# Transposing the first half of each mixed-form normalisation with 16-bit DMA transposes instead of TensorE

A Trainium2 kernel in Tile, reviewed for correctness before it was run.

## The reference

~~~python
import jax, jax.numpy as jnp
from jax import lax
import numpy as np
D_MODEL = 2048
BATCH = 1
SEQ = 256
DEPTH = 1
N_MEM = 256
EPS = 1e-5
D_MIX = D_MODEL
D_A = D_MIX // 2
D_B = D_MIX - D_A
CHUNK = 128
A_GROUPS = 8
A_GROUP_DIM = D_A // A_GROUPS
HEAD_DIM = 64
B_Q_HEADS = D_B // HEAD_DIM
B_KV_HEADS = 2
B_GROUP = B_Q_HEADS // B_KV_HEADS
WINDOW = 128
BLOCK = 128
X_HEADS = 4
X_HEAD_DIM = D_MODEL // X_HEADS
D_FF = 5632
IN_COLS = 2 * D_A + D_B + 2 * B_KV_HEADS * HEAD_DIM
NEG = -1e30
kernel_name = "hybrid_sgu_swa_sink_macaron_layer"
def rmsnorm(x, g):
    xf = x.astype(jnp.float32)
    y = xf * lax.rsqrt(jnp.mean(xf * xf, axis=-1, keepdims=True) + EPS)
    return (y * g.astype(jnp.float32)).astype(x.dtype)
def swiglu(x, w_gate, w_up, w_down):
    return (jax.nn.silu(x @ w_gate) * (x @ w_up)) @ w_down
def spatial_gating(z_uv, g_v, w_s, b_s):
    b, s, _ = z_uv.shape
    z = jax.nn.gelu(z_uv, approximate=False)
    u, v = z[..., :D_A], z[..., D_A:]
    v = rmsnorm(v, g_v)
    v = v.reshape(b, s // CHUNK, CHUNK, A_GROUPS, A_GROUP_DIM)
    causal = jnp.tril(jnp.ones((CHUNK, CHUNK), dtype=bool))
    ws = jnp.where(causal[None], w_s, jnp.zeros_like(w_s))
    sv = jnp.einsum('gts,bnsgc->bntgc', ws, v) + jnp.transpose(b_s)[None, None, :, :, None]
    return u * sv.reshape(b, s, D_A)
def window_attention_sinks(q, k, v, sinks):
    b, s, _ = q.shape
    nb = s // BLOCK
    q = q.reshape(b, nb, BLOCK, B_KV_HEADS, B_GROUP, HEAD_DIM)
    k = k.reshape(b, nb, BLOCK, B_KV_HEADS, HEAD_DIM)
    v = v.reshape(b, nb, BLOCK, B_KV_HEADS, HEAD_DIM)
    pad = ((0, 0), (1, 0), (0, 0), (0, 0), (0, 0))
    kk = jnp.concatenate([jnp.pad(k, pad)[:, :-1], k], axis=2)
    vv = jnp.concatenate([jnp.pad(v, pad)[:, :-1], v], axis=2)
    scores = jnp.einsum('bnqkgd,bnskd->bnkgqs', q, kk,
                        preferred_element_type=jnp.float32) * (HEAD_DIM ** -0.5)
    qpos = jnp.arange(BLOCK)[:, None] + BLOCK
    kpos = jnp.arange(2 * BLOCK)[None, :]
    diff = qpos - kpos
    band = (diff >= 0) & (diff < WINDOW)
    first = (jnp.arange(nb)[:, None, None] == 0) & (kpos[None] < BLOCK)
    mask = band[None] & ~first
    scores = jnp.where(mask[None, :, None, None], scores, NEG)
    sink = jnp.broadcast_to(
        sinks.astype(jnp.float32).reshape(1, 1, B_KV_HEADS, B_GROUP, 1, 1),
        scores.shape[:-1] + (1,))
    probs = jax.nn.softmax(jnp.concatenate([scores, sink], axis=-1), axis=-1)[..., :-1]
    out = jnp.einsum('bnkgqs,bnskd->bnqkgd', probs.astype(vv.dtype), vv)
    return out.reshape(b, s, D_B)
def cross_attention(hn, memn, w_q, w_kv, w_o):
    b, s, _ = hn.shape
    m = memn.shape[1]
    q = (hn @ w_q).reshape(b, s, X_HEADS, X_HEAD_DIM)
    kv = memn @ w_kv
    k = kv[..., :D_MODEL].reshape(b, m, X_HEADS, X_HEAD_DIM)
    v = kv[..., D_MODEL:].reshape(b, m, X_HEADS, X_HEAD_DIM)
    scores = jnp.einsum('bshd,bmhd->bhsm', q, k,
                        preferred_element_type=jnp.float32) * (X_HEAD_DIM ** -0.5)
    probs = jax.nn.softmax(scores, axis=-1).astype(v.dtype)
    out = jnp.einsum('bhsm,bmhd->bshd', probs, v).reshape(b, s, D_MODEL)
    return out @ w_o
def setup_inputs(seed: int = 0) -> dict:
    key = jax.random.key(seed)
    ks = jax.random.split(key, 32)
    L, D, F = DEPTH, D_MODEL, D_FF
    def nrm(k, shape, scale):
        return jax.random.normal(k, shape, dtype=jnp.float32) * scale
    def gain(k, shape):
        return 1.0 + 0.05 * jax.random.normal(k, shape, dtype=jnp.float32)
    return {
        "x": nrm(ks[0], (BATCH, SEQ, D), 1.0),
        "mem": nrm(ks[1], (BATCH, N_MEM, D), 1.0),
        "g_ffn1": gain(ks[2], (L, D)),
        "w1_gate": nrm(ks[3], (L, D, F), D ** -0.5),
        "w1_up": nrm(ks[4], (L, D, F), D ** -0.5),
        "w1_down": nrm(ks[5], (L, F, D), F ** -0.5),
        "g_mix": gain(ks[6], (L, D)),
        "w_in": nrm(ks[7], (L, D, IN_COLS), D ** -0.5),
        "g_v": gain(ks[8], (L, D_A)),
        "w_s": nrm(ks[9], (L, A_GROUPS, CHUNK, CHUNK), 0.5 * CHUNK ** -0.5),
        "b_s": 1.0 + 0.1 * jax.random.normal(ks[10], (L, A_GROUPS, CHUNK), dtype=jnp.float32),
        "sinks": nrm(ks[11], (L, B_Q_HEADS), 0.5),
        "g_a_out": gain(ks[12], (L, D_A)),
        "g_b_out": gain(ks[13], (L, D_B)),
        "w_out": nrm(ks[14], (L, D_MIX, D), D_MIX ** -0.5),
        "g_x": gain(ks[15], (L, D)),
        "g_mem": gain(ks[16], (L, D)),
        "w_xq": nrm(ks[17], (L, D, D), D ** -0.5),
        "w_xkv": nrm(ks[18], (L, D, 2 * D), D ** -0.5),
        "w_xo": nrm(ks[19], (L, D, D), D ** -0.5),
        "g_ffn2": gain(ks[20], (L, D)),
        "w2_gate": nrm(ks[21], (L, D, F), D ** -0.5),
        "w2_up": nrm(ks[22], (L, D, F), D ** -0.5),
        "w2_down": nrm(ks[23], (L, F, D), F ** -0.5),
        "g_final": gain(ks[24], (D,)),
    }
def reference(x, mem, g_ffn1, w1_gate, w1_up, w1_down, g_mix, w_in, g_v, w_s, b_s,
              sinks, g_a_out, g_b_out, w_out, g_x, g_mem, w_xq, w_xkv, w_xo,
              g_ffn2, w2_gate, w2_up, w2_down, g_final):
    o_q = 2 * D_A
    o_k = o_q + D_B
    o_v = o_k + B_KV_HEADS * HEAD_DIM
    h = x
    for l in range(DEPTH):
        h = h + 0.5 * swiglu(rmsnorm(h, g_ffn1[l]), w1_gate[l], w1_up[l], w1_down[l])
        z = rmsnorm(h, g_mix[l]) @ w_in[l]
        y_a = spatial_gating(z[..., :o_q], g_v[l], w_s[l], b_s[l])
        y_b = window_attention_sinks(z[..., o_q:o_k], z[..., o_k:o_v], z[..., o_v:], sinks[l])
        y = jnp.concatenate([rmsnorm(y_a, g_a_out[l]), rmsnorm(y_b, g_b_out[l])], axis=-1)
        h = h + y @ w_out[l]
        h = h + cross_attention(rmsnorm(h, g_x[l]), rmsnorm(mem, g_mem[l]),
                                w_xq[l], w_xkv[l], w_xo[l])
        h = h + 0.5 * swiglu(rmsnorm(h, g_ffn2[l]), w2_gate[l], w2_up[l], w2_down[l])
    return rmsnorm(h, g_final)
_drawn_inputs = setup_inputs
def setup_inputs(seed=0):
    import zlib
    import numpy as np
    out = dict(_drawn_inputs(seed))
    spreads = {}
    factors = {'g_v': 7.448, 'sinks': 4.316, 'g_x': 8.0, 'g_mem': 8.0, 'g_ffn2': 3.952}
    for name, (base, spread) in spreads.items():
        noise = np.random.default_rng([zlib.crc32(name.encode()), seed]).standard_normal(out[name].shape)
        drawn = base * np.exp(spread * noise) if base else spread * noise
        out[name] = __import__('jax').numpy.asarray(drawn.astype(out[name].dtype))
    for name, factor in factors.items():
        out[name] = (out[name] * factor).astype(out[name].dtype)
    return out
~~~

## The kernel before

This version passed the check below.

Parts that the change does not touch are left out, as marked.

~~~python
from contextlib import ExitStack
import concourse.bass as bass
import concourse.tile as tile
from concourse import mybir
from concourse.masks import make_identity
from concourse._compat import with_exitstack
F32 = mybir.dt.float32
F32R = mybir.dt.float32r
U16 = mybir.dt.uint16
AF = mybir.ActivationFunctionType
ALU = mybir.AluOpType
AX = mybir.AxisListType
P = 128
T = 256
TB = 2
D = 2048
DA = 1024
EPS = 1e-5
WARM = 11
NEG = -1e30
NG = D // 512
PINNED = {mybir.EngineType.PE}
G_FFN1, G_MIX, G_X, G_MEM, G_FFN2, G_Y, B_S = 0, 16, 32, 48, 64, 80, 96
N_SMALL = 104
# ... lines 25 to 47 left out
):
    nc = tc.nc
    ctx.enter_context(tc.manual_schedule(engines=PINNED))
    const = ctx.enter_context(tc.tile_pool(name="const", bufs=1))
    stream = ctx.enter_context(tc.tile_pool(name="stream", bufs=2))
    fp = ctx.enter_context(tc.tile_pool(name="fp", bufs=14))
    mid = ctx.enter_context(tc.tile_pool(name="mid", bufs=12))
    tmp = ctx.enter_context(tc.tile_pool(name="tmp", bufs=6))
    tiny = ctx.enter_context(tc.tile_pool(name="tiny", bufs=4))
    acc = ctx.enter_context(tc.tile_pool(name="acc", bufs=4, space=bass.MemoryType.PSUM))
    trp = ctx.enter_context(tc.tile_pool(name="trp", bufs=4, space=bass.MemoryType.PSUM))
# ... lines 59 to 62 left out
    def m4(s):
        return mid.tile([P, 1024], F32, tag="m4", name=nm(s))
    def s2(s):
        return tmp.tile([P, 512], F32, tag="s2", name=nm(s))
    def bank(s):
        return trp.tile([P, 512], F32, tag="tr", name=nm(s))
    sm = const.tile([P, N_SMALL], F32, name="sm")
    nc.scalar.dma_start(sm, small)
    ones = const.tile([P, P], F32, name="ones")
    nc.vector.memset(ones, 1.0)
    def silu_table():
        t = tiny.tile([P, 1], F32, tag="warmed", name=nm("warmed"))
# ... lines 75 to 79 left out
    ident = const.tile([P, P], F32, name="ident")
    make_identity(nc, ident)
    snk = const.tile([P, 16], F32, name="snk")
    nc.gpsimd.dma_start(snk, sinks.to_broadcast([P, 16]))
    mhalf = const.tile([P, 2], F32, name="mhalf")
    nc.gpsimd.memset(mhalf, -0.5)
    band = const.tile([P, 256], F32, name="band")
    nc.gpsimd.memset(band, 0.0)
    nc.gpsimd.affine_select(
        out=band[:, :P], in_=band[:, :P], compare_op=ALU.is_gt, fill=NEG,
        base=0, pattern=[[1, P]], channel_multiplier=-1,
    )
    nc.gpsimd.affine_select(
        out=band[:, P:], in_=band[:, P:], compare_op=ALU.is_ge, fill=NEG,
        base=0, pattern=[[-1, P]], channel_multiplier=1,
    )
    h = const.tile([P, TB, D], F32, name="h")
    def rstd_of(parts, n, width, nt=TB):
        ss = tiny.tile([P, nt], F32, tag="ss", name=nm("ss"))
        if n > 1:
            nc.vector.tensor_reduce(out=ss, in_=parts, axis=AX.X, op=ALU.add)
        else:
            ss = parts.rearrange("p t n -> p (t n)")
        ms = tiny.tile([P, nt], F32, tag="ms", name=nm("ms"))
        nc.vector.tensor_scalar(ms, ss, 1.0 / width, EPS, op0=ALU.mult, op1=ALU.add)
        rs = tiny.tile([P, nt], F32, tag="rs", name=nm("rs"), bufs=8)
        nc.gpsimd.tensor_tensor(rs, ms, mhalf[:, :nt], ALU.pow)
        return rs
    def square_into(parts_ap, src, width):
        junk = s2("junk")
        nc.scalar.activation(junk[:, :width], src, AF.Square, accum_out=parts_ap)
    def split_scaled(hi, lo, src, g):
        nc.scalar.activation(hi, src, AF.Copy, scale=g)
        nc.vector.scalar_tensor_tensor(
            out=lo, in0=src, scalar=g, in1=hi.bitcast(F32), op0=ALU.mult, op1=ALU.subtract
        )
    def split(hi, lo, src):
        nc.scalar.copy(hi, src)
        nc.vector.tensor_tensor(lo, src, hi.bitcast(F32), ALU.subtract)
    def products(o, passes):
        for i, (a, b) in enumerate(passes):
            nc.tensor.matmul(o, a, b, start=i == 0, stop=i == len(passes) - 1)
    BASE = {
        "N": ("A11", "A21", "A12", "A22"),
        "C": ("A11", "A12", "A21", "A22"),
        "S": ("A21", "A11", "A22", "A12"),
        "D": ("A21", "A11", "A22", "A12"),
    }
    SUMS = {"N": (), "C": ("S3", "S5"), "S": ("S3", "S1", "S2", "S4"), "D": ("S3", "S1", "S2", "S4")}
    shared = []
    def form(s):
        return [fp.tile([P, 4, P], F32R, tag=t, name=nm(s + t)) for t in ("fh", "fl")]
    class Pair:
        def __init__(self, s, kind, base=None):
            self.kind = kind
            self.base = base or form(s)
            if kind in "SD":
                self.sums = form(s)
                if kind == "D":
                    self.more = [
                        const.tile([P, 2, P], F32R, tag="more" + t, name=nm(s + "more")) for t in "hl"
                    ]
            elif kind == "C":
                if not shared:
                    shared.append(form(s))
                    self.sums = [t[:, :2, :] for t in shared[0]]
                else:
                    self.sums = [t[:, 2:, :] for t in shared.pop()]
        def __getitem__(self, key):
            name, kind = key
            names, part = BASE[self.kind], self.base
            if name not in names:
                names, part = SUMS[self.kind], self.sums
# ... lines 153 to 155 left out
            return part[0][:, i, :], part[1][:, i, :]
    def fill(s, p, raw):
        f = s2(s + "f").rearrange("p (k t) -> p k t", k=4)
        if p.kind == "C":
            f = f[:, :2, :]
            nc.vector.tensor_tensor(f, raw[:, 0:2, :], raw[:, 2:4, :], ALU.subtract)
        elif p.kind in "SD":
            nc.vector.tensor_tensor(
                f[:, 0:2, :], raw[:, 0:1, :].to_broadcast([P, 2, P]), raw[:, 1:3, :], ALU.subtract
            )
        split(p.base[0], p.base[1], raw)
        if p.kind in "SD":
            nc.vector.tensor_tensor(f[:, 2, :], raw[:, 1, :], f[:, 1, :], ALU.subtract)
            nc.vector.tensor_tensor(f[:, 3, :], raw[:, 3, :], f[:, 2, :], ALU.subtract)
        if p.kind != "N":
            split(p.sums[0], p.sums[1], f)
        if p.kind == "D":
            d = s2(s + "d")[:, :256].rearrange("p (k t) -> p k t", k=2)
            nc.vector.tensor_tensor(d, raw[:, 1::2, :], raw[:, 0::2, :], ALU.subtract)
            split(p.more[0], p.more[1], d)
    def laid(kind, k, tb):
        return BASE[kind].index(f"A{tb + 1}{k + 1}")
    def transposed(s, kind, src):
        ps = bank(s).rearrange("p (k t) -> p k t", k=4)
        for k in range(2):
            for tb in range(TB):
                nc.tensor.transpose(ps[:, laid(kind, k, tb), :], src(tb, k), ident)
        return ps
    def row_tile(kind, v, k):
        return v[:, k::2, :] if kind == "C" else v[:, 2 * k:2 * k + 2, :]
    def pair_from_rows(s, kind, src, gcol):
        ps = transposed(s, kind, src)
        p = Pair(s, kind)
        if kind != "N":
            raw = s2(s + "r").rearrange("p (k t) -> p k t", k=4)
        for k in range(2):
            g = sm[:, gcol + k:gcol + k + 1]
            if kind == "N":
                hi, lo = [row_tile("N", t, k) for t in p.base]
                split_scaled(hi, lo, row_tile("N", ps, k), g)
            else:
                nc.scalar.activation(row_tile(kind, raw, k), row_tile(kind, ps, k), AF.Copy, scale=g)
        if kind != "N":
            fill(s, p, raw)
        return p
    def rows_of(srcT, i):
        return srcT[i * T:(i + 1) * T, :].rearrange("(k p) t -> p k t", p=P)
    def row_loaded(p, raw, i, k, gcol):
        c = gcol + 2 * i + k
        hi, lo = [row_tile("N", t, k) for t in p.base]
        split_scaled(hi, lo, raw[:, k, :].rearrange("p (b t) -> p b t", b=2), sm[:, c:c + 1])
    def load_blocks(s, kind, srcT, i):
        raw = s2(s + "r").rearrange("p (k t) -> p k t", k=4)
        src = rows_of(srcT, i)
        for tb in range(TB):
            a, b = laid(kind, 0, tb), laid(kind, 1, tb)
            nc.gpsimd.dma_start(raw[:, a:b + 1:b - a, :], src[:, :, tb * P:(tb + 1) * P])
        return raw
    def pair_normalized(s, kind, raw, i, gcol, by_token):
        turned = 1 if kind == "S" else 0
        for k in range(2):
            c = gcol + 2 * i + k
            o = row_tile(kind, raw, k)
            nc.vector.scalar_tensor_tensor(
                out=o, in0=o, scalar=sm[:, c:c + 1], in1=by_token[:, turned:turned + 2, :],
                op0=ALU.mult, op1=ALU.mult,
            )
        p = Pair(s, kind)
        fill(s, p, raw)
        return p
    SLOT = {"B12": 0, "B11": 1, "B22": 2, "B21": 3}
    PRODUCTS = {
        "N": (
# ... lines 229 to 249 left out
    def load(s, w, kind, pieces, between):
        raw = stream.tile([P, 4, 512], F32, tag="raw", name=nm(s + "w"), bufs=3)
        wh = stream.tile([P, 4, 512], F32R, tag="wh", name=nm(s + "wh"))
        wl = stream.tile([P, 4, 512], F32R, tag="wl", name=nm(s + "wl"))
        b = {name: (wh[:, i, :], wl[:, i, :]) for name, i in SLOT.items()}
        if kind == "S":
            nc.sync.dma_start(raw, w)
            t = stream.tile([P, 4, 512], F32, tag="t", name=nm(s + "t"), bufs=1)
            nc.vector.tensor_tensor(
# ... lines 259 to 263 left out
            for i, names in enumerate((("T1", "T3"), ("T2", "T4"))):
                th, tl = [
                    stream.tile([P, 2, 512], F32R, tag=f"{n}{i}", name=nm(s + n), bufs=1)
# ... lines 267 to 271 left out
        elif pieces:
            for n, i in enumerate(pieces):
                between(n)
                nc.sync.dma_start(raw[:, i, :], w[:, i, :])
                split(wh[:, i, :], wl[:, i, :], raw[:, i, :])
        else:
            nc.sync.dma_start(raw, w)
            split(wh, wl, raw)
        return b
    chunks_done = {}
    class Unit:
# ... lines 283 to 311 left out
        def passes(self, kind, p, b, by_bank):
# ... lines 313 to 320 left out
            for name, *terms in order:
                if name not in self.banks:
                    pool, tag = (trp, "tr") if name in self.late else (acc, "acc")
                    self.banks[name] = pool.tile([P, 512], F32, tag=tag, name=nm(self.s + name))
# ... lines 325 to 342 left out
    ends = [None]
    def side_add(gen):
        side.append([now[0], gen])
    def side_run(item):
# ... lines 347 to 362 left out
    def until(done):
        while not done():
            side_run(side[0])
    def have(pairs, i):
        until(lambda: pairs[i] is not None)
        return pairs[i]
    pending = []
    later = []
# ... lines 371 to 405 left out
    BLOCKS = (("P2", 0, 0), ("Q3", 0, 1), ("R", 1, 1), ("Q4", 1, 0))
    def unit(s, w, cb, pairs, late, beside=None, alone=()):
        u = Unit(s, "N" * 8, alone=alone)
        for i in range(8):
            push(
                u, i, w[i, cb], lambda i=i: have(pairs, i),
                (lambda: late({(tb, j): u[name] for name, tb, j in BLOCKS})) if i == 7 else None,
                beside=beside,
            )
    def narrow_unit(s, w, pairs, late, beside):
        ps = []
        for c in range(2):
            raw = stream.tile([P, 8, 256], F32, tag="raw", name=nm(s + "w"), bufs=3)
            wh = stream.tile([P, 8, 256], F32R, tag="wh", name=nm(s + "wh"))
            wl = stream.tile([P, 8, 256], F32R, tag="wl", name=nm(s + "wl"))
            nc.sync.dma_start(raw, w[c, 0])
            split(wh, wl, raw)
            beside(c)
            def run(c=c, wh=wh, wl=wl):
                if c == 0:
                    ps.extend(acc.tile([P, 512], F32, tag="acc", name=nm(s)) for _ in range(TB))
                for k in range(8):
                    p = have(pairs, (c * 8 + k) // 2)
                    side_step()
                    for tb in range(TB):
                        hi, lo = p[f"A{tb + 1}{k % 2 + 1}", "N"]
                        for i, (x, y) in enumerate(((hi, wh), (lo, wh), (hi, wl))):
                            nc.tensor.matmul(
                                ps[tb][:, :256], x, y[:, k, :],
# ... lines 435 to 437 left out
    KINDS = "DCSCSCSC"
    FEWER, MORE = "CCSCSCSC", "SCSCSCSC"
    ORDER = ((0, 1, 2, 3, 4, 5, 6, 7), (0, 1, 3, 2, 4, 5, 6, 7))
    KINDS_M = "CCSCSCSC"
    KINDS_MIX = "CCCSCCSC"
    KINDS_X = "CCCSCSCC"
    KINDS_O = "NNNSNSNN"
    HALVES_O = ("NNNNNSNN", "NNNSNSNN")
    LATE_O = ("P1", "Q5", "Q6", "Q7")
    KINDS_D = "NNSNSNSN" + "NSNSNSN" + "NNSNSNN"
    def seven_early(u, got):
        for name in ("p1", "v", "z"):
            got[name] = s2(u.s + name)
        nc.scalar.copy(got["p1"], u["P1"])
        nc.vector.tensor_tensor(got["v"], u["Q6"], got["p1"], ALU.subtract)
        nc.vector.tensor_tensor(got["z"], u["Q7"], got["v"], ALU.add)
    def seven_late(u, got, dst):
        p1, v, z = got["p1"], got["v"], got["z"]
        nc.vector.tensor_tensor(dst(0, 0), u["P2"], p1, ALU.add)
        nc.vector.tensor_tensor(dst(1, 1), u["Q5"], z, ALU.add)
        nc.vector.tensor_tensor(v, u["Q5"], v, ALU.add)
        nc.vector.tensor_tensor(dst(0, 1), u["Q3"], v, ALU.add)
        nc.vector.tensor_tensor(dst(1, 0), u["Q4"], z, ALU.subtract)
    def seven_unit(s, kinds, w, cb, pairs, dst, late=None, beside=None, alone=(), order=range(8)):
        kinds = "".join(kinds[i] for i in order)
        u = Unit(s, kinds, alone=alone, sparse=True)
        got = {}
        def end():
            if dst is None:
                at = {(0, 0): got["p1"], (1, 1): s2(s), (0, 1): got["v"], (1, 0): got["z"]}
                seven_late(u, got, lambda tb, j: at[tb, j])
                late(at)
                return
            seven_late(u, got, dst)
            if late is not None:
                late()
        for i in range(8):
            push(
                u, i, w[order[i], cb], lambda i=i: have(pairs, order[i]),
                lambda i=i: (i == kinds.rindex("S") and seven_early(u, got), i == 7 and end()),
                beside=beside,
            )
    def adds(s, c, j0, on_block=None):
        def hb(tb, j):
            return h[:, tb, (j0 + j) * 512:(j0 + j + 1) * 512]
        def add(into, src, tb, j, op=ALU.add):
            nc.vector.scalar_tensor_tensor(
                out=into, in0=src, scalar=c, in1=hb(tb, j), op0=ALU.mult, op1=op
            )
        def early(u):
            p1, v, z = s2(s + "p1"), s2(s + "v"), s2(s + "z")
            nc.scalar.activation(p1, u["P1"], AF.Copy, scale=c)
            nc.vector.scalar_tensor_tensor(
                out=v, in0=u["Q6"], scalar=c, in1=p1, op0=ALU.mult, op1=ALU.subtract
# ... lines 492 to 498 left out
                nc.vector.tensor_tensor(hb(0, 0), hb(0, 0), p1, ALU.add)
                nc.vector.tensor_tensor(hb(0, 1), hb(0, 1), v, ALU.add)
                nc.vector.tensor_tensor(hb(1, 1), hb(1, 1), z, ALU.add)
                nc.vector.tensor_tensor(hb(1, 0), hb(1, 0), z, ALU.subtract)
            if on_block is None:
                later.append((2, rest))
            else:
                later.append((0, rest))
        def late(u, blocks=range(TB)):
            for name, tb, j in BLOCKS:
                if tb in blocks:
                    add(hb(tb, j), u[name], tb, j)
                    if on_block is not None:
                        on_block(j0 + j, tb)
        return early, late
    def added_unit(s, w, cb, pairs, on_block):
        kinds = HALVES_O[cb]
        u = Unit(s, kinds, LATE_O, clear=True)
        early, end = adds(s, 1.0, 2 * cb, on_block)
        last = len(kinds) - 1
        for i in range(len(kinds)):
            push(
                u, i, w[i, cb],
                lambda i=i: (have(pairs, 7 if i == kinds.index("S") else i), pairs[i])[1],
                lambda i=i: early(u) if i == kinds.rindex("S") else end(u) if i == last else None,
            )
    def ffn(s, get, rs, wgu, wd, on_block, first=None, on_token_block=None):
        acts = [None] * 22
        pairs = [None] * 22
        def rows_done(c, rows_):
            turned_ = m4(s + "a").bitcast(U16).rearrange("p (b c t) -> p b c t", b=TB, c=8)
            def turned(tb):
                w = s2(s + "w").bitcast(U16)
                nc.scalar.copy(
                    w.rearrange("p (h c) -> p h c", h=2),
                    rows_[tb].bitcast(U16).rearrange("p (c h) -> p h c", h=2),
                )
                nc.sync.dma_start_transpose(turned_[:, tb], w)
                for q in range(2):
                    acts[2 * c + q] = turned_
            for tb in range(TB):
                later.append((tb, lambda tb=tb: turned(tb)))
        def joined(i):
            turned_ = have(acts, i).rearrange("p b (h c) t -> p b c t h", h=2)
            raw = s2(s + "r")
            words = raw.bitcast(U16).rearrange("p (i t h) -> p i t h", i=4, h=2)
            q = 2 * (i % 2)
            for tb in range(TB):
                j, k = laid(KINDS_D[i], 0, tb), laid(KINDS_D[i], 1, tb)
                nc.scalar.copy(words[:, j:k + 1:k - j], turned_[:, tb, q:q + 2])
            return raw.rearrange("p (i t) -> p i t", i=4)
        def gated(up, sg, r, tb):
            nc.scalar.activation(
                sg[1], sg[0], AF.Silu, scale=1.0 if r is None else r[:, tb:tb + 1]
            )
            if r is None:
                nc.vector.tensor_tensor(sg[1], up, sg[1], ALU.mult)
            else:
                nc.vector.scalar_tensor_tensor(
                    out=sg[1], in0=up, scalar=r[:, tb:tb + 1], in1=sg[1], op0=ALU.mult, op1=ALU.mult
                )
        def inner(i):
            if pairs[i] is None:
                raw = joined(i)
                pairs[i] = Pair(s + "a", KINDS_D[i])
                fill(s + "a", pairs[i], raw)
        def gu_unit(c):
            got = {}
            def late(u):
                r = rs()
                c22 = s2(s + "u")
                at = {(0, 0): got["p1"], (1, 1): c22, (0, 1): got["v"], (1, 0): got["z"]}
                seven_late(u, got, lambda tb, j: at[tb, j])
                gated(at[0, 1], (at[0, 0], at[0, 0]), r, 0)
                gated(c22, (at[1, 0], at[1, 0]), r, 1)
                rows_done(c, (at[0, 0], at[1, 0]))
# ... lines 575 to 590 left out
        def plain_gu_unit(c):
# ... lines 592 to 594 left out
            def late():
                r = rs0()
                sg = [s2(s + "sg") for _ in range(TB)]
                for tb, (g, up) in enumerate((("P2", "Q3"), ("Q4", "R"))):
                    gated(u[up], (u[g], sg[tb]), r, tb)
                rows_done(c, sg)
            pieces = {0: (1, 0, 3, 2), 1: (1, 3, 0, 2)}
            for i in range(8):
                push(
                    u, i, wgu[i, c], lambda i=i: have(pairs_, i), late if i == 7 else None,
                    pieces=pieces.get(i), beside=prep, before=before,
                )
# ... lines 607 to 615 left out
        for n, idx in enumerate(turns):
# ... lines 617 to 620 left out
            for q, i in enumerate(idx):
                at += 1
                def ahead(q, at=at, kinds=kinds):
                    inner(seq[min(at, len(seq) - 1)])
                    todo = [j for j in seq[at + 1:at + 7] if pairs[j] is None]
                    if kinds[q] == "N" and todo:
                        inner(todo[0])
# ... lines 628 to 633 left out
                push(
                    u, q, wd[i, half], lambda i=i: (inner(i), pairs[i])[1],
                    lambda q=q, u=u, early=early, late=late, kinds=kinds, ending=ending:
                        (q == kinds.rindex("S") and early(u),
                         q == len(kinds) - 1 and ending is None and late(u)),
                    beside=ahead, ending=ending,
                )
    def next_norm(s, gcol, kinds="NNNNNNNN"):
        mixed = "S" in kinds
        parts = tiny.tile([P, TB, NG], F32, tag="parts", name=nm("parts"))
        pairs = [None] * 8
        done = [0] * NG
        st = {}
        def on_block(j, tb):
            square_into(parts[:, tb, j:j + 1], h[:, tb, j * 512:(j + 1) * 512], 512)
            done[j] += 1
            if not mixed:
                if done[j] == TB:
                    make(j, lambda tb, c: h[:, tb, c:c + P])
            elif j < 2:
                if done[0] + done[1] == 2 * TB:
                    st["est"] = rstd_of(parts[:, :, :2], 2, 1024)
                    def first():
                        yield 1
                        for i in range(2):
                            scaled(i)
                    side_add(first())
            elif done[j] == TB:
                scaled(j)
        def scaled(j):
            r = m4(s + "s").rearrange("p (b c) -> p b c", b=TB)
            for tb in range(TB):
                nc.scalar.activation(
                    r[:, tb], h[:, tb, j * 512:(j + 1) * 512], AF.Copy, scale=st["est"][:, tb:tb + 1]
                )
            make(j, lambda tb, c: r[:, tb, c - j * 512:c - j * 512 + P])
        def make(j, src):
            def work():
                for i in (2 * j, 2 * j + 1):
                    yield 4 if i % 2 == 0 and mixed else 1
                    pairs[i] = pair_from_rows(
                        s, kinds[i], lambda tb, k: src(tb, (2 * i + k) * P), gcol + 2 * i
                    )
            side_add(work())
        def rs():
            if "rs" not in st:
                st["rs"] = rstd_left(parts, st["est"]) if mixed else rstd_of(parts, NG, D)
            return st["rs"]
        return pairs, on_block, rs
    def rstd_left(parts, est):
        ss = tiny.tile([P, TB], F32, tag="ss", name=nm("ss"))
        nc.vector.tensor_reduce(out=ss, in_=parts, axis=AX.X, op=ALU.add)
        ms = tiny.tile([P, TB], F32, tag="ms", name=nm("ms"))
        nc.vector.tensor_scalar(ms, ss, 1.0 / D, EPS, op0=ALU.mult, op1=ALU.add)
        nc.vector.tensor_tensor(ms, ms, est, ALU.mult)
        nc.vector.tensor_tensor(ms, ms, est, ALU.mult)
        rs = tiny.tile([P, TB], F32, tag="rs", name=nm("rs"), bufs=8)
        nc.gpsimd.tensor_tensor(rs, ms, mhalf, ALU.pow)
        return rs
    n0 = []
    n1 = [None] * 8
    parts1 = tiny.tile([P, TB, NG], F32, tag="parts", name=nm("parts"))
    rs1 = []
    quad = []
    ahead = []
    def first_pairs(i, piece=None):
        if i % 2 == 0 and not piece:
            quad[:] = [
                mid.tile([P, 2, 4, P], F32R, tag="m4", name=nm("n0" + t)) for t in ("h", "l")
            ]
        if not piece:
            n0.append(Pair("n0", "N", [t[:, i % 2] for t in quad]))
            if piece is not None:
                ahead.append(s2("n0r").rearrange("p (k t) -> p k t", k=2))
        for k in range(2) if piece is None else (piece // 2,) if piece in (0, 2) else ():
            if piece is not None:
                nc.sync.dma_start(ahead[0][:, k, :], xT[k * P:(k + 1) * P, :])
            row_loaded(n0[i], ahead[0], i, k, G_FFN1)
        if piece in (None, 2):
            ahead.pop()
    def prep1(i):
        if i < 7:
            ahead.append(s2("n0r").rearrange("p (k t) -> p k t", k=2))
            nc.sync.dma_start(ahead[0], rows_of(xT, i + 1))
        for j in {3:(0,1),4:(2,3)}.get(i, ()):
            blocks_of_x(j)
# ... lines 720 to 726 left out
    def blocks_of_x(j0):
        for j in (j0,):
            cols = slice(j * 512, (j + 1) * 512)
            nc.sync.dma_start(h[:, :, cols], x[:, cols].rearrange("(b p) d -> p b d", p=P))
    def normalized(j):
        r = m4("n1s").rearrange("p (b c) -> p b c", b=TB)
        for tb in range(TB):
            nc.scalar.activation(
                r[:, tb], h[:, tb, j * 512:(j + 1) * 512], AF.Copy, scale=rs1[0][:, tb:tb + 1]
            )
        def work():
            for q in range(2):
                yield 3 if q == 0 else 1
                n1[2 * j + q] = pair_from_rows(
                    "n1", KINDS[2 * j + q],
                    lambda tb, k: r[:, tb, (2 * q + k) * P:(2 * q + k + 1) * P],
                    G_FFN1 + 4 * j + 2 * q,
                )
        side_add(work())
    shared.clear()
    n2, on2, rs2_ = next_norm("n2", G_MIX, KINDS_MIX)
    ffn(
        "f1", lambda i: have(n1, i), lambda: None, w1_gu, w1_down, on2,
        first=(n0, first_pairs, prep1, lambda: rs1[0]),
    )
    mT = [None] * 8
    shared.clear()
    partsm = tiny.tile([P, TB, NG], F32, tag="parts", name=nm("parts"))
    loaded = []
    def beside_queries(i):
# ... lines 757 to 762 left out
        if i % 2 and i < 8:
            j = i // 2
            for tb in range(TB):
                loaded.append(s2("mr"))
                nc.gpsimd.dma_start(loaded[tb], mem[tb * P:(tb + 1) * P, j * 512:(j + 1) * 512])
    qs = [m4("qs") for _ in range(TB)]
    qT = [None] * 2
    def late_q(pq):
        rs2 = rs2_()
        for name, tb, j in BLOCKS:
            nc.scalar.activation(
                qs[tb][:, j * 512:(j + 1) * 512], pq[tb, j], AF.Copy, scale=rs2[:, tb:tb + 1]
            )
        side_add(queries())
    def queries():
        for j in range(2):
            qt = m4("qT").rearrange("p (c t) -> p c t", c=4)
            for c in range(0, 4, 2):
                yield 1 if j or c else 4
                pt = bank("qTp")
                for i in range(2):
                    for tb in range(TB):
# ... lines 785 to 788 left out
                        )
                nc.scalar.copy(qt[:, c:c + 2, :], pt.rearrange("p (c t) -> p c t", c=2))
            qT[j] = qt
    seven_unit("q", KINDS_MIX, w_in, 2, n2, None, late_q, beside_queries)
    by_token = const.tile([P, 3, P], F32, name="by_token")
    def spread():
        rsm = rstd_of(partsm, NG, D)
        yield 2
        dg = s2("dg")[:, :T].rearrange("p (b t) -> p b t", b=TB)
        for tb in range(TB):
            nc.vector.tensor_scalar_mul(dg[:, tb, :], ident, rsm[:, tb:tb + 1])
        yield 4
        ps = bank("by_token")[:, :T]
        for tb in range(TB):
            nc.tensor.matmul(ps[:, tb * P:(tb + 1) * P], ones, dg[:, tb, :], start=True, stop=True)
        nc.scalar.copy(by_token[:, :2, :].rearrange("p b t -> p (b t)"), ps)
        nc.scalar.copy(by_token[:, 2, :], ps[:, :P])
    kd, vv = [], []
    kv_rows = m4("kv")
    kT = [
        [kv_rows[:, g * T:(g + 1) * T] for g in range(2)],
        [const.tile([P, T], F32, tag="more" + t, name="kT" + t) for t in "hl"],
# ... lines 811 to 814 left out
    def beside_kv(c):
        if c == 0:
            beside_queries(8)
        else:
            side_add(spread())
    def late_kv(pkv):
        rs2 = rs2_()
        for tb in range(TB):
            k2 = s2("kd")[:, :256].rearrange("p (g a d) -> p g a d", g=2, a=2)
            src = pkv[tb][:, :P].rearrange("p (g d) -> p g d", g=2)
            for dup in range(2):
                nc.vector.tensor_scalar_mul(k2[:, :, dup, :], src, rs2[:, tb:tb + 1])
            v2 = kv_rows[:, 512 + tb * P:512 + (tb + 1) * P]
            nc.vector.tensor_scalar_mul(v2, pkv[tb][:, P:256], rs2[:, tb:tb + 1])
            kd.append(k2)
            vv.append(v2)
        side_add(keys())
        for lane in range(2):
            side_add(attend(lane))
    narrow_unit("kv", w_in_kv, n2, late_kv, beside_kv)
    def keys():
        yield 3
        pk = bank("kTp")
        for g in range(2):
# ... lines 839 to 843 left out
        for a in range(2):
            half = slice(a * 64, (a + 1) * 64)
            for g in range(2):
                nc.vector.tensor_copy(kT[a][g][half], pk[half, g * T:(g + 1) * T])
    yb = [m4("yb") for _ in range(TB)]
    partsb = tiny.tile([P, TB, 2], F32, tag="partsb", name="partsb")
    attended = []
    def attend(lane):
        yield 6 + 3 * lane
        until(lambda: qT[1] is not None)
        for n in range(TB):
# ... lines 855 to 859 left out
            den = tiny.tile([P, 8], F32, tag="den", name=nm("den"))
            esk = tiny.tile([P, 8], F32, tag="esk", name=nm("esk"))
            for q0 in [b + par for par in range(2) for b in range(0, 8, 2 * per)]:
# ... lines 863 to 865 left out
                for a in range(per):
# ... lines 867 to 872 left out
                    )
                sc = s2("scs")
                sv = sc.rearrange("p (a s) -> p a s", a=per)
                bnd = band[:, 256 - span:].unsqueeze(1).to_broadcast([P, per, span])
# ... lines 877 to 879 left out
                mx = tiny.tile([P, 4], F32, tag="mx", name=nm("mx"))
# ... lines 881 to 884 left out
                nmx = tiny.tile([P, 4], F32, tag="nmx", name=nm("nmx"))
                nc.vector.tensor_scalar_mul(nmx[:, :per], mx[:, :per], -1.0)
                for a in range(per):
# ... lines 888 to 890 left out
                    )
                yield 7
                pt = bank("pT")
                for a in range(per):
                    for b in range(ns):
# ... lines 896 to 898 left out
                        )
                pts = s2("pTs")
                nc.vector.tensor_copy(pts, pt)
                yield 4
                po = bank("wop")[:, :per * 64].rearrange("p (a d) -> p a d", a=per)
                for a in range(per):
                    for b in range(ns):
# ... lines 906 to 911 left out
                        )
                nc.scalar.copy(ybh[:, hs, :], po)
                yield 1
            nc.scalar.activation(esk, esk, AF.Exp)
            nc.vector.tensor_tensor(den, den, esk, ALU.add)
# ... lines 917 to 919 left out
            attended.append(n)
    wst = m4("wst")
    nc.gpsimd.dma_start(wst, wsT)
    wsv = wst.rearrange("p (g t) -> p g t", g=8)
    nc.gpsimd.affine_select(
        out=wsv, in_=wsv, compare_op=ALU.is_ge, fill=0.0,
        base=0, pattern=[[0, 8], [1, P]], channel_multiplier=-1,
    )
    gv = m4("gv")
    nc.gpsimd.dma_start(gv, rows[0:1, :DA].to_broadcast([P, DA]))
    v = [m4("v") for _ in range(TB)]
    partsv = tiny.tile([P, TB, 2], F32, tag="partsv", name="partsv")
    rsv = []
    def late_v(pv_):
        rs2 = rs2_()
        for name, tb, j in BLOCKS:
            nc.scalar.activation(
                v[tb][:, j * 512:(j + 1) * 512], pv_[tb, j], AF.Gelu, scale=rs2[:, tb:tb + 1]
            )
        for name, tb, j in BLOCKS:
# ... lines 940 to 951 left out
    def beside_mT(i):
        if loaded:
            mT[i - 2] = pair_normalized("mT", KINDS_M[i - 2], loaded.pop(), i - 2, G_MEM, by_token)
        if 1 <= i <= 8:
            loaded.append(load_blocks("mT", KINDS_M[i - 1], memT, i - 1))
    ya = [m4("u") for _ in range(TB)]
    partsa = tiny.tile([P, TB, 2], F32, tag="partsa", name="partsa")
    ny = [None] * 8
    def late_u(pu):
        rs2 = rs2_()
        for name, tb, j in BLOCKS:
            nc.scalar.activation(
                ya[tb][:, j * 512:(j + 1) * 512], pu[tb, j], AF.Gelu, scale=rs2[:, tb:tb + 1]
            )
        side_add(gate())
    unit("u", w_in, 0, n2, late_u, beside_u, alone=(0,7))
    YFORMS = (9, 10, 11, 16, 16, 17, 17, 18)
    def y_pairs(s, rows_, parts, gcol, k0):
        rs = rstd_of(parts, 2, DA)
        yield 2
        for tb in range(TB):
            nc.vector.tensor_scalar_mul(rows_[tb], rows_[tb], rs[:, tb:tb + 1])
        for i in range(4):
            yield 6 if i == 0 else 1
            while sum(chunks_done.get(n, 0) for n in ("mk0", "mk1", "wo")) < YFORMS[k0 + i]:
                yield 2
# ... lines 978 to 1015 left out
    def m4r(s):
        return mid.tile([P, 1024], F32R, tag="m4", name=nm(s))
    def split4(s, src):
        hi, lo = m4r(s), m4r(s)
        split(hi, lo, src)
        return hi, lo
    mk = [None] * 4
    def memory_keys(hd, rows_):
        flat = m4("mkT")
        dst = flat.rearrange("p (k t) -> p k t", k=4)
# ... lines 1026 to 1050 left out
    XS = float(512 ** -0.5)
    xo = [None] * 8
    def attend_memory(hd, rows_):
# ... lines 1054 to 1071 left out
        mx = tiny.tile([P, TB], F32, tag="xmx", name=nm("xmx"))
# ... lines 1073 to 1075 left out
        den = tiny.tile([P, TB], F32, tag="xden", name=nm("xden"))
# ... lines 1077 to 1092 left out
        ph, pl = [
            tmp.tile([P, 512], F32R, tag="s2", name=nm("xpTs")).rearrange("p (b t) -> p b t", b=2)
# ... lines 1095 to 1141 left out
    partsf = [tiny.tile([P, NG], F32, tag="partsf", name=nm("partsf")) for _ in range(TB)]
    hg = [[m4("hg") for _ in range(2)] for _ in range(TB)]
    known = [tiny.tile([P, 1], F32, tag="known", name=nm("known")) for _ in range(TB)]
# ... lines 1145 to 1161 left out
    def finished(tb):
        ms = tiny.tile([P, 1], F32, tag="ms", name=nm("ms"))
# ... lines 1164 to 1166 left out
        rs = tiny.tile([P, 1], F32, tag="rs", name=nm("rs"), bufs=8)
# ... lines 1168 to 1182 left out
def kernel(**inputs):
# ... lines 1184 to 1234 left out
    args = [
        nc.dram_tensor(k, v.shape, mybir.dt.from_np(v.dtype), kind="ExternalInput").ap()
        for k, v in arrays.items()
    ]
    args.append(nc.dram_tensor("out", (T, D), F32, kind="ExternalOutput").ap())
# ... lines 1240 to 1244 left out
~~~

## The change

The first two 512-column blocks of every mixed-form `next_norm` become available while the second half of the previous projection is still running. This change takes their transposes off TensorE. Each scaled row block is split into its two 16-bit halves, transposed by `dma_start_transpose`, then reassembled into fp32 words and scaled by the gain in `pair_joined`. The helpers are factored out of the feed-forward code, which already transposes its activations this way. Longer yields leave the DMA time to land before the pairs are built.

~~~diff
--- before.py
+++ after.py
@@ -115,8 +115,20 @@
         )
     def split(hi, lo, src):
         nc.scalar.copy(hi, src)
         nc.vector.tensor_tensor(lo, src, hi.bitcast(F32), ALU.subtract)
+    def turned_rows(s, dst, src):
+        w = s2(s + "w").bitcast(U16)
+        nc.scalar.copy(
+            w.rearrange("p (h c) -> p h c", h=2), src.bitcast(U16).rearrange("p (c h) -> p h c", h=2)
+        )
+        nc.sync.dma_start_transpose(dst, w)
+    def tile_turned(s):
+        return m4(s).bitcast(U16).rearrange("p (b c t) -> p b c t", b=TB, c=8)
+    def by_block(turned):
+        return turned.rearrange("p b (h c) t -> p b c t h", h=2)
+    def words_of(raw, n):
+        return raw.bitcast(U16).rearrange("p (i t h) -> p i t h", i=n, h=2)
     def products(o, passes):
         for i, (a, b) in enumerate(passes):
             nc.tensor.matmul(o, a, b, start=i == 0, stop=i == len(passes) - 1)
     BASE = {
@@ -194,8 +206,27 @@
                 hi, lo = [row_tile("N", t, k) for t in p.base]
                 split_scaled(hi, lo, row_tile("N", ps, k), g)
             else:
                 nc.scalar.activation(row_tile(kind, raw, k), row_tile(kind, ps, k), AF.Copy, scale=g)
+        if kind != "N":
+            fill(s, p, raw)
+        return p
+    def pair_joined(s, kind, turned, c, gcol):
+        raw = s2(s + "r")
+        words = words_of(raw, 4)
+        for tb in range(TB):
+            j, k = laid(kind, 0, tb), laid(kind, 1, tb)
+            nc.scalar.copy(words[:, j:k + 1:k - j], by_block(turned)[:, tb, c:c + 2])
+        raw = raw.rearrange("p (k t) -> p k t", k=4)
+        p = Pair(s, kind)
+        for k in range(2):
+            g = sm[:, gcol + k:gcol + k + 1]
+            src = row_tile(kind, raw, k)
+            if kind == "N":
+                hi, lo = [row_tile("N", t, k) for t in p.base]
+                split_scaled(hi, lo, src, g)
+            else:
+                nc.scalar.activation(src, src, AF.Copy, scale=g)
         if kind != "N":
             fill(s, p, raw)
         return p
     def rows_of(srcT, i):
@@ -525,24 +556,19 @@
     def ffn(s, get, rs, wgu, wd, on_block, first=None, on_token_block=None):
         acts = [None] * 22
         pairs = [None] * 22
         def rows_done(c, rows_):
-            turned_ = m4(s + "a").bitcast(U16).rearrange("p (b c t) -> p b c t", b=TB, c=8)
+            t = tile_turned(s + "a")
             def turned(tb):
-                w = s2(s + "w").bitcast(U16)
-                nc.scalar.copy(
-                    w.rearrange("p (h c) -> p h c", h=2),
-                    rows_[tb].bitcast(U16).rearrange("p (c h) -> p h c", h=2),
-                )
-                nc.sync.dma_start_transpose(turned_[:, tb], w)
+                turned_rows(s, t[:, tb], rows_[tb])
                 for q in range(2):
-                    acts[2 * c + q] = turned_
+                    acts[2 * c + q] = t
             for tb in range(TB):
                 later.append((tb, lambda tb=tb: turned(tb)))
         def joined(i):
-            turned_ = have(acts, i).rearrange("p b (h c) t -> p b c t h", h=2)
+            turned_ = by_block(have(acts, i))
             raw = s2(s + "r")
-            words = raw.bitcast(U16).rearrange("p (i t h) -> p i t h", i=4, h=2)
+            words = words_of(raw, 4)
             q = 2 * (i % 2)
             for tb in range(TB):
                 j, k = laid(KINDS_D[i], 0, tb), laid(KINDS_D[i], 1, tb)
                 nc.scalar.copy(words[:, j:k + 1:k - j], turned_[:, tb, q:q + 2])
@@ -665,9 +691,20 @@
             for tb in range(TB):
                 nc.scalar.activation(
                     r[:, tb], h[:, tb, j * 512:(j + 1) * 512], AF.Copy, scale=st["est"][:, tb:tb + 1]
                 )
-            make(j, lambda tb, c: r[:, tb, c - j * 512:c - j * 512 + P])
+            if j < 2:
+                t = tile_turned(s + "t")
+                for tb in range(TB):
+                    turned_rows(s, t[:, tb], r[:, tb])
+                def work():
+                    for q in range(2):
+                        yield 6 if q == 0 else 3
+                        i = 2 * j + q
+                        pairs[i] = pair_joined(s, kinds[i], t, 2 * q, gcol + 2 * i)
+                side_add(work())
+            else:
+                make(j, lambda tb, c: r[:, tb, c - j * 512:c - j * 512 + P])
         def make(j, src):
             def work():
                 for i in (2 * j, 2 * j + 1):
                     yield 4 if i % 2 == 0 and mixed else 1
~~~

## The check

The check is the build for the chip, then a run in the instruction-level simulator with its race detector on. The run must end, and the outputs must be finite and agree with the reference within bounds. The ways it can end:

A. it passes
B. a data race: two accesses to the same memory (SBUF, PSUM or DRAM) that nothing orders, a PSUM bank conflict among them
C. a semaphore race: a wait that different increments can meet, or an increment or clear that is not ordered with a wait and can change what the wait sees
D. deadlock or hang: instructions wait on each other for ever, whether the build finds the cycle, the simulator stops, or the run times out
E. NaN or inf turns up in an output or on the way
F. wrong values: finite, but they differ from the reference by more than the check allows
G. a read of memory that was never written or still holds another tile's data, or an access out of bounds
H. the build refuses the kernel: no space, an operand or instruction that the hardware rules do not allow, or a check of the builder such as low-precision accumulation
I. the chip stops the program with an error

## The review, before the run

**Layout.** `r[:, tb]` is [128, 512] fp32, or 1024 uint16. `turned_rows` writes `w` as (h c), so w column = h·512 + col. The transpose fills `t[:, tb]` as [128, 8, 128], with block index h·4 + c. `by_block` splits `(h c)` with h=2, leaving c in 0..3.

`pair_joined(..., 2 * q, ...)` takes blocks 2q and 2q+1. The old source was column (2i+k)·128 − 512j, which with i = 2j+q is (2q+k)·128. The two agree.

**Placement in the pair.** `laid` gives these slots for k=0,1:
- C: tb0 → 0,1; tb1 → 2,3.
- S: tb0 → 1,3; tb1 → 0,2.

The slice `j:k + 1:k - j` covers exactly those, so all four slots of `raw` are written before being read. `row_tile` then selects A11/A21 for k=0 (C: `k::2`) or A21/A11 (S), which is the right gain column. `gcol + 2 * i` is the same argument as before. In-place `activation(src, src)` is elementwise and safe.

**Numerics.** uint16 through ScalarE's fp32 is exact below 2^24, so the bits survive. The feed-forward path already relies on this.

**Ordering.** `r`, `w`, `t` and `raw` are all pool tiles, so Tile orders activation → copy → DMA → copy. Every transpose is issued from `nc.sync`, so there is no second crossbar stream; the Trainium skill's DMA page warns about two streams in flight together. Nothing here adds manual semaphores.

**Closures.** `t`, `j` and `r` are locals of each `scaled` call. `work` does not see a rebinding.

**PSUM.** Four pairs no longer take a `trp` bank. Pressure falls, which matters where `LATE_O` puts four accumulators in the same four-bank pool.

**s2 (6 slots).** In code order each `w` dies at its DMA before the next one is written. `raw` plus `f` is what `pair_from_rows` already used. With `p1`, `v`, `z` held, that makes five.

**fp (14 slots each of fh and fl).** The yields 6/3 may change creation order to 0,2,1,3. For CCCS that is 2,1,2,2 new forms, total 7, as before. C pairs may share a form with a different partner, but `shared` pairs them by creation order and stays consistent. Building later overlaps less with the previous unit's forms. In the second `w_out` half at its first S chunk, seven old forms plus seven new ones fit 14.

**m4 (12 slots) is the least trusted place.** Before, `r0` and `r1` were live together. Now `scaled(1)` peaks at `t0`, `r1`, `t1`: three instead of two.
- After the first feed-forward, all 11 activation tiles were consumed by `inner` before the last half-0 unit finished, so three fit easily.
- During `w_out`, memory keys and, presumably, values occupy slots. Unsplit they would be about eight, giving 11. The hidden lines could hold one or two more, and a thirteenth live tile could be a slot deadlock at build.
- `ya` and `yb` are read out by the chunk counts in `YFORMS` (18, two chunks into `w_out`), so they should be gone by then.

**Side queue.** `have` forces `side[0]` until the pair exists, so longer yields cannot leave a pair missing. `work` calls no `until`, so it cannot re-enter itself.

**Build.** The one new operand form is a size-changing `bitcast(U16)` on a slice, `r[:, tb]`. Its last dimension is contiguous and its offset is a whole element, so it should scale cleanly. The transpose shapes equal those already accepted.

Chances: A 0.67, B 0.03, C 0.01, D 0.16, E 0.01, F 0.04, G 0.02, H 0.05, I 0.01.

Forecast: A.

## The result

The version passed the check. It also gave the right result on a Trainium2 chip.

## Which parts matter

Each of these was run through the same check:

- the change without its part at lines 529 to 538 (from `turned_ = m4(s + "a").bitcast(U16).rearrange("p (b c t) -> p b c t", b`) of the kernel before: passed the check

## Why

The change replaces a fp32 TensorE transpose for blocks `j < 2` with a 16-bit DMA transpose and a re-join. It needs three things: every word returns to its place with its bits intact, reads follow writes, and the pools have slots.

**Bits.** `turned_rows` splits each fp32 word with `"p (c h) -> p h c"`, and `words_of` rebuilds it with `h` innermost again. The two copies move uint16 values, all below 2^24, so a pass through an fp32 datapath keeps them exact. The feed-forward path already used the same split, transpose and join in the version that passed. Dropping or swapping `h` in one of the two views would mix high and low halves and give wrong values.

**Indices.** With h first, block h·4 + c of `t[:, tb]` holds column block c. `pair_joined(s, kinds[i], t, 2 * q, gcol + 2 * i)` takes c = 2q and 2q+1. The old source column was (2i+k)·128 − 512j, which is (2q+k)·128 for i = 2j+q. Passing `q` in place of `2 * q` would take the wrong columns for q = 1. `gcol + 2 * q` would take the wrong gains for j = 1.

**Slots in the pair.** For C, `laid` gives 0,1 and 2,3. For S it gives 1,3 and 0,2. The slice `j:k + 1:k - j` names exactly those, so both `tb` trips together fill all four blocks before `row_tile` reads them. A fixed step of 1 would be right for C and wrong for S.

**Order.** `r`, `w`, `t` and `raw` are pool tiles, so Tile derives the chain from scaling to splitting copy to `dma_start_transpose` to joining copy. The longer yields only shift where the work is issued. The values do not rest on them, because each read of `t` depends on the transpose that wrote its part whatever the yield; the order in which the pairs take their slots can change with them. Every DMA transpose in the printed code goes out on `nc.sync`, one descriptor stream.

**PSUM and PE.** The four pairs of blocks 0 and 1 no longer call `bank`, so they take no `trp` slot and put no transposes into TensorE's pinned order. A unit still cannot run ahead of its operand, since `have` runs the side queue until the pair exists.

**SBUF slots.** This is the place the review trusted least. In code order the old path held two scaled `r` tiles. The new one reaches three `m4` tiles in the second `scaled` call: the first turned tile, the second `r` and its turned tile. The build found no deadlock over the 12 slots, so the extra tile fits with the code left out as well as the code printed.

**What the runs settle.** The full change passed. So did the change without the rewritten `rows_done`, where the old inline split and transpose stay. That piece is therefore neutral for this check, as expected of a refactor that builds the same views. Apart from the kernel before, which also passed, no run leaves out the new branch in `scaled`, and none changes its yields or the pool sizes. How many `m4` slots were left, and whether shorter yields would also pass, is not run. The slips named above are derived from the code and not run either.

## On a chip

This version also gave the right result on a Trainium2 chip, so the simulator pass is not the only evidence. The Trainium skill's page "DMA: Bandwidth & Descriptors" says that two transposing streams in flight together can silently corrupt both outputs; all printed DMA transposes use `nc.sync`, but transposes in lines left out cannot be seen. Whether the change saves time on the chip is shown by nothing above.

## The review in hindsight

The forecast was right. The deciding step was tracing one column through both paths, ending in "The two agree", together with working `laid` and the slice out for both C and S. Those closed the likeliest ways to get wrong values.

The review also picked the sensible place to distrust. It counted `m4` as "three instead of two" and said that hidden lines could hold more; the build then showed that they do not hold too much. The 0.16 on a deadlock reflected code that could not be read and was a fair reserve.

One step could be said more fully: "In code order each `w` dies at its DMA before the next one is written" is a right count in code order, but the slot is free only when the transpose has completed. That costs no more than a wait here, because a later `w` can simply wait for the DMA and nothing the DMA needs waits for that `w`, but the review could have said so.

## What to carry to other kernels

When a transpose moves from TensorE to 16-bit DMA transposes, trace one element through the split, the block order and the join, and do so for every layout the result may take. Then count slots again, because the new path gives up PSUM banks but holds an SBUF tile for the turned data. Check also that all transposing DMAs stay on one stream, since the skill's DMA page describes silent corruption when two are in flight together.
